# A change to a kernel

A Trainium2 kernel in Tile for eight cores. Each change is traced through the code before it is run; then its result is given, and at the end why.

## The inputs

From the reference program:

~~~python
D_MODEL = 1024
BATCH = 1
SEQ = 256
DEPTH = 2
GLA_HEADS = 4
GLA_DK = 32
GLA_DV = 64
GLA_LOWRANK = 16
GLA_GATE_TAU = 16.0
MOBA_HEADS = 8
MOBA_HD = 64
MOBA_BLOCK = 256
MOBA_TOPK = 3
MOBA_QCHUNK = 128
ROT_DIM = MOBA_HD // 4
ROPE_THETA = 500000.0
HGRN_HEADS = 4
HGRN_DK = 64
HGRN_DV = 64
LIN_CHUNK = 16
GLA_KW = GLA_HEADS * GLA_DK
GLA_VW = GLA_HEADS * GLA_DV
MOBA_W = MOBA_HEADS * MOBA_HD
HGRN_KW = HGRN_HEADS * HGRN_DK
HGRN_VW = HGRN_HEADS * HGRN_DV
MIX_WIDTH = GLA_VW + MOBA_W + HGRN_VW
IN_SPLITS = (GLA_KW, GLA_KW, GLA_VW, GLA_VW, GLA_LOWRANK,
             MOBA_W, MOBA_W, MOBA_W,
             HGRN_KW, HGRN_KW, HGRN_VW, HGRN_VW)
IN_COLS = sum(IN_SPLITS)
MOE_GROUPS = 4
MOE_EXPERTS_PER_GROUP = 4
MOE_N_EXPERTS = MOE_GROUPS * MOE_EXPERTS_PER_GROUP
MOE_TOPK = 2
MOE_FF = 512
NORM_EPS = 1e-6
kernel_name = 'hymba_style_gla_moba_hgrn2_hmoe'
_drawn_inputs = setup_float32
def setup_float32(seed: int = 0) -> dict:
    key = jax.random.key(0)
    ks = jax.random.split(key, 17)
    f32 = jnp.float32
    nrm = lambda k, shape, s: jax.random.normal(k, shape, f32) * s
    gain = lambda k, shape: 1.0 + 0.02 * jax.random.normal(k, shape, f32)
    return {
        'x': nrm(ks[0], (BATCH, SEQ, D_MODEL), 1.0),
        'attn_norm_g': gain(ks[1], (DEPTH, D_MODEL)),
        'w_in': nrm(ks[2], (DEPTH, D_MODEL, IN_COLS), D_MODEL ** -0.5),
        'gla_gk_w2': nrm(ks[3], (DEPTH, GLA_LOWRANK, GLA_KW), GLA_LOWRANK ** -0.5),
        'gla_gk_b': nrm(ks[4], (DEPTH, GLA_KW), 0.1),
        'gla_norm_g': gain(ks[5], (DEPTH, GLA_DV)),
        'moba_qnorm_g': gain(ks[6], (DEPTH, MOBA_HD)),
        'moba_knorm_g': gain(ks[7], (DEPTH, MOBA_HD)),
        'hgrn_lb_param': nrm(ks[8], (DEPTH, HGRN_KW), 1.0),
        'hgrn_norm_g': gain(ks[9], (DEPTH, HGRN_DV)),
        'w_out': nrm(ks[10], (DEPTH, MIX_WIDTH, D_MODEL), MIX_WIDTH ** -0.5),
        'ffn_norm_g': gain(ks[11], (DEPTH, D_MODEL)),
        'w_router_group': nrm(ks[12], (DEPTH, D_MODEL, MOE_GROUPS), D_MODEL ** -0.5),
        'w_router_expert': nrm(ks[13], (DEPTH, D_MODEL, MOE_N_EXPERTS), D_MODEL ** -0.5),
        'w_exp_gate': nrm(ks[14], (DEPTH, MOE_N_EXPERTS, D_MODEL, MOE_FF), D_MODEL ** -0.5),
        'w_exp_up': nrm(ks[15], (DEPTH, MOE_N_EXPERTS, D_MODEL, MOE_FF), D_MODEL ** -0.5),
        'w_exp_down': nrm(ks[16], (DEPTH, MOE_N_EXPERTS, MOE_FF, D_MODEL), MOE_FF ** -0.5),
    }
def setup_float32(seed=0):
    import zlib
    import numpy as np
    out = dict(_drawn_inputs(seed))
    spreads = {}
    factors = {'moba_qnorm_g': 4.238, 'moba_knorm_g': 6.873}
    for name, (base, spread) in spreads.items():
        noise = np.random.default_rng([zlib.crc32(name.encode()), seed]).standard_normal(out[name].shape)
        drawn = base * np.exp(spread * noise) if base else spread * noise
        out[name] = __import__('jax').numpy.asarray(drawn.astype(out[name].dtype))
    for name, factor in factors.items():
        out[name] = (out[name] * factor).astype(out[name].dtype)
    return out
def setup_inputs():
    return {k: jnp.asarray(v).astype(jnp.bfloat16) for k, v in setup_float32(0).items()}
~~~

## The kernel

This version passes the check below. Parts that the changes do not touch are left out, as marked.

~~~python
import numpy as np
import ml_dtypes
from concourse import mybir
import concourse.bass as bass
F32 = mybir.dt.float32
BF = mybir.dt.bfloat16
HF = mybir.dt.float16
ACT = mybir.ActivationFunctionType
ALU = mybir.AluOpType
AX = mybir.AxisListType
EX = ("core_a", "core_b", "hbm")
GROUPS = [list(range(8))]
EPS = 1e-6
C = 64
FLOOR = -80.0
ZZ, QQ, KF, MQ, MK, MV, VV, GG = [64 * i for i in range(8)]
def input_shard_spec():
    return {
        "w_exp_gate": (None, EX, None, None),
        "w_exp_up": (None, EX, None, None),
        "w_exp_down": (None, EX, None, None),
        "w_out": (None, None, EX),
        "w_router_group": (None, EX, None),
        "w_router_expert": (None, EX, None),
        "ffn_norm_g": (None, EX),
    }
def _tables():
    s = np.arange(128)[:, None]
    t = np.arange(128)[None, :]
    dec = np.zeros((128, 9, 128), np.float32)
    msk = np.zeros((128, 8, 128), np.float32)
    for l in range(7):
        h = 1 << l
        base = t - t % (2 * h)
        mid = base + h
        right = t >= mid
        dec[:, l, :] = np.where(right, (s >= mid) & (s <= t), (s > t) & (s < mid))
        msk[:, l, :] = (s // (2 * h) == t // (2 * h)) & (s % (2 * h) < h) & (t % (2 * h) >= h)
    dec[:, 7, :] = s > t
    dec[:, 8, :] = s <= t
    msk[:, 7, :] = s == t
    p = np.arange(128)
    mcol = np.zeros((128, 356), np.float32)
    for i in range(32):
        for slot, lv in enumerate((0, 1, 2, 3, 4, 7)):
            mcol[:, slot * 32 + i] = msk[p, lv, 32 * (p // 32) + i]
    mcol[:, 224:256] = msk[:, 5, 32:64]
    mcol[:, 256:320] = msk[:, 6, 64:128]
    mcol[:, 320:352] = msk[:, 5, 96:128]
    mcol[p, 352 + p // 32] = 1.0
    ident = (s == t).astype(np.float32)
    upper = (s < t).astype(np.float32)
    neg = np.where(t <= s, 0.0, -1e30).astype(np.float32)
    ht = np.concatenate([ident, upper, np.broadcast_to(np.arange(C)[None], (128, C)), mcol, dec.reshape(128, -1)], axis=1).astype(np.float16)
    bt = np.concatenate([ident, neg], axis=1).astype(ml_dtypes.bfloat16)
    inv = 500000.0 ** (-(np.arange(0, 16, 2, dtype=np.float32) / 16.0))
    ang = np.arange(256, dtype=np.float32)[:, None] * inv[None, :].astype(np.float32)
    cs, sn = np.cos(ang), np.sin(ang)
    cc = np.concatenate([cs, cs], 1).reshape(2, 128, 16).transpose(1, 0, 2).reshape(128, 32)
    ss = np.concatenate([-sn, sn], 1).reshape(2, 128, 16).transpose(1, 0, 2).reshape(128, 32)
    ft = np.concatenate([cc, ss], axis=1).astype(np.float32)
    co = np.zeros((8, 8 + 64), np.float32)
    for c in range(8):
        g = c < 4
# ... lines 65 to 68 left out
        if g:
            co[c, 8:8 + 32] = 1.0
    return ht, bt, ft, co
def kernel(tc, ins, outs):
    nc = tc.nc
# ... lines 74 to 84 left out
    def bcast(ap):
        return ap.partition_broadcast(128).rearrange("q a d -> q (a d)")
    with tc.sbuf_pool(name="sb", bufs=1) as sb, tc.psum_pool(name="ps", bufs=7) as ps, tc.psum_pool(name="pw", bufs=1) as pw:
        scratch = pw.tile([128, 512], F32, name="scratch")
        def bank(name, shape, dt=F32):
            return ps.tile(shape, dt, name=name, tag="bank")
        main = [True]
        NL = (1, 1)
        late = []
        def after(dma, inst):
            tc.add_manual_dep(dma.ins, inst.ins.name, mybir.DependencyInfo(mybir.DependencyClass.Sync, mybir.DependencyReason.DATA), reason="load pacing")
        def order(inst, prev):
            if not main[0]:
                return
            tc.add_manual_dep(inst.ins, prev.ins.name, mybir.DependencyInfo(mybir.DependencyClass.NoSync, mybir.DependencyReason.SCHED_ONLY), reason="issue order")
        table = [nc.scalar.preload_act_table_set("natural_log_exp_and_others")]
        xd = ins["x"][0].rearrange("(t p) d -> p t d", p=128)
        x_tm = sb.tile([128, 2, 1024], BF, name="x_tm", tag="x_tm")
        bt = sb.tile([128, bt_np.shape[1]], BF, name="bt")
        g8 = sb.tile([8, 128], BF, name="g8")
        co = sb.tile([128, 72], F32, name="co")
        w2 = sb.tile([16, 2, 32], BF, name="w2")
        ht = sb.tile([128, ht_np.shape[1]], HF, name="ht")
        ft = sb.tile([128, ft_np.shape[1]], F32, name="ft")
        NH = 256 + C + 356
        idh = ht[:, 0:128]
        upp = ht[:, 128:256]
        iota = ht[:, 256:256 + C]
        mskm = ht[:, 256 + C:256 + C + 352]
        blk = ht[:, 256 + C + 352:NH]
        decm = ht[:, NH:NH + 9 * 128]
        idb = bt[:, 0:128]
        neg = bt[:, 128:256]
        idf_t = sb.tile([128, 128], F32, name="idf")
        idf = idf_t[:]
        cosT = ft[:, 0:32].rearrange("p (t f) -> p t f", t=2)
# ... lines 121 to 123 left out
        W = [sb.tile([128, 8, 512], BF, name=f"w{l}") for l in range(2)]
        WL = [sb.tile([128, 8, 16], BF, name=f"wl{l}") for l in range(2)]
        WO = [sb.tile([128, 8, 128], BF, name=f"wo{l}") for l in range(2)]
        Wg = [[sb.tile([128, 8, 512], BF, name=f"wg{l}{e}") for e in range(2)] for l in range(2)]
        Wu = [[sb.tile([128, 8, 512], BF, name=f"wu{l}{e}") for e in range(2)] for l in range(2)]
        Wd = [[sb.tile([128, 4, 1024], BF, name=f"wd{l}{e}") for e in range(2)] for l in range(2)]
# ... lines 130 to 135 left out
        nrm = sb.tile([128, 4, 2, 64], BF, name="nrm")
        def load_norm(eng, i, nm):
            return eng.dma_start(out=nrm[:, i, :, :].rearrange("p l d -> p (l d)"), in_=bcast(ins[nm].rearrange("(o l) d -> o (l d)", o=1)))
        load_norm(nc.scalar, 0, "moba_qnorm_g")
# ... lines 140 to 149 left out
        def load_attn(l, cols):
            wi = ins["w_in"][l].rearrange("(k p) n -> p k n", p=128)
            r = []
            for col in cols:
                if col is None:
                    r.append(nc.sync.dma_start(out=WL[l][:], in_=wi[:, :, 768:784]))
                else:
                    r.append(nc.sync.dma_start(out=W[l][:, :, col:col + 64], in_=wi[:, :, bass.ds(offs[col], 64)]))
            return r
        def load_out(l):
            wod = ins["w_out"][l]
            return [
                nc.sync.dma_start(out=WO[l][0:64, 0:4, :], in_=wod[0:256, :].rearrange("(r p) n -> p r n", p=64)),
                nc.sync.dma_start(out=WO[l][0:64, 4:8, :], in_=wod[768:1024, :].rearrange("(r p) n -> p r n", p=64)),
                nc.sync.dma_start(out=WO[l][64:128, :, :], in_=wod[256:768, :].rearrange("(r p) n -> p r n", p=64)),
            ]
        def load_expert(l, e, which):
            r = []
            for nm, t, kt in (("w_exp_gate", Wg, 8), ("w_exp_up", Wu, 8), ("w_exp_down", Wd, 4)):
                if nm[6] not in which:
                    continue
                src = ins[nm][l, e].rearrange("(k p) n -> p k n", p=128)
                for hf in range(2):
                    sl = slice(hf * kt // 2, (hf + 1) * kt // 2)
                    r.append(nc.sync.dma_start(out=t[l][e][:, sl, :], in_=src[:, sl, :]))
            return r
        def snap(k):
            offs[k] = nc.sync.snap(offs[k])
# ... lines 178 to 184 left out
        gb = sb.tile([128, 2, 32], BF, name="gb")
        lbp = sb.tile([128, 2, 64], BF, name="lbp")
# ... lines 187 to 189 left out
        for k in (MQ, MK, MV, VV, GG):
            snap(k)
            load_attn(0, (k,))
        gd.append(nc.gpsimd.dma_start(out=ht[:, 0:NH], in_=ht_d[:, 0:NH]))
        gd.append(nc.gpsimd.dma_start(out=ft[:], in_=ft_d[:, :]))
        gd.append(load_norm(nc.gpsimd, 2, "gla_norm_g"))
        gd.append(load_norm(nc.gpsimd, 3, "hgrn_norm_g"))
        for p, d in zip(gd, gd[1:]):
            order(d, p)
        nc.sync.dma_start(out=lbp[:], in_=ins["hgrn_lb_param"][:, bass.ds(nc.sync.snap(head * 64), 64)].partition_broadcast(128))
        xs = sb.tile([128, 2, 128], BF, name="xs")
        nc.vector.tensor_copy(xs[:], x_tm[:, :, bass.ds(vp * 128, 128)])
        load_out(0)
        rb = sb.tile([128, 2, 20], BF, name="rb")
        nc.sync.dma_start(out=rb[:, :, 0:4], in_=ins["w_router_group"].rearrange("l p n -> p l n"))
        nc.sync.dma_start(out=rb[:, :, 4:20], in_=ins["w_router_expert"].rearrange("l p n -> p l n"))
        gf = sb.tile([128, 2], BF, name="gf")
        for i in range(2):
            nc.sync.dma_start(out=gf[:, i:i + 1], in_=ins["ffn_norm_g"][i].unsqueeze(1))
        ga = sb.tile([128, 1], BF, name="ga")
        nc.sync.dma_start(out=ga[:], in_=ins["attn_norm_g"][1, bass.ds(pid * 128, 128)].unsqueeze(1))
        load_expert(0, 0, "gu")
        late.append(load_expert(0, 1, "gu")[2:] + load_expert(0, 0, "d") + load_expert(0, 1, "d"))
        ones_h = sb.tile([128, 256], HF, name="ones_h")
        nc.vector.memset(ones_h[:], 1.0)
        ones_b = sb.tile([128, 1], BF, name="ones_b")
        nc.vector.memset(ones_b[:], 1.0)
        def rsqrt(out, in_, scale):
            i = nc.scalar.activation(out, in_, ACT.Ln, bias=EPS, scale=scale)
            order(i, table[0])
            return nc.scalar.activation(out, out, ACT.Exp, scale=-0.5)
        def exchange(*parts):
            with tc.collective(replica_groups=GROUPS, shared_outs=[d for d, _, _ in parts], sems=len(parts)) as cc:
                incs = [cc.remote_dma_broadcast_einops(d, s, remote_sem=cc.sems[i], **kw) for i, (d, s, kw) in enumerate(parts)]
                for i, (d, s, kw) in enumerate(parts):
                    cc.wait_inc(cc.sems[i], incs[i], acquire=[d])
        def warm(n, prev, wait=None, eng=None):
            for _ in range(n if main[0] else 0):
                i = (eng or nc.tensor).matmul(scratch[:, 0:256], lhsT=ones_h[:, 0:128], rhs=ones_h[:], start=True, stop=True)
                if prev is not None:
                    order(i, prev)
                if wait is not None:
                    after(i, wait)
        def bc3(ap, t=2):
            return ap.unsqueeze(1).to_broadcast([128, t, ap.shape[-1]])
        def prepare(l):
            w = W[l]
            w2m = sb.tile([16, 64], BF, name=f"w2m{l}")
# ... lines 238 to 242 left out
            wlTs = sb.tile([16, 8, 128], BF, name=f"wlTs{l}", tag="wlTs")
# ... lines 244 to 248 left out
        class Queue:
            def __init__(self, eng):
                self.eng, self.prev = eng, None
            def __getattr__(self, op):
                def call(*a, **k):
                    i = getattr(self.eng, op)(*a, **k)
                    if self.prev is not None:
                        order(i, self.prev)
                    self.prev = i
                    return i
                return call
        consts = []
        class Held:
            def __init__(self, hold):
                self.hold = hold
            def __getattr__(self, op):
                def call(*a, **k):
                    i = getattr(nc.gpsimd, op)(*a, **k)
                    if self.hold is not None:
                        order(i, self.hold)
                    return i
                return call
        def constants(l, hold=None):
            pool = Held(hold)
            zqb = sb.tile([128, 128], F32, name=f"zqb{l}")
            (nc.vector if l == 0 else pool).memset(zqb[:], 0.0)
            (nc.vector if l == 0 else pool).tensor_scalar(zqb[:, 0:32], gb[:, l, :], isG, None, op0=ALU.mult)
            ch = sb.tile([128, 64], F32, name=f"ch{l}")
            if l == 0:
                pool.memset(ch[:], 1.0)
                pool.tensor_scalar(ch[:], ch[:], isH, None, op0=ALU.mult)
            qkg = sb.tile([128, 128], F32, name=f"qkg{l}")
            pool.tensor_scalar(qkg[:, 0:64], nrm[:, 0, l, :], 0.125, None, op0=ALU.mult)
            pool.tensor_copy(qkg[:, 64:128], nrm[:, 1, l, :])
            ln_g = sb.tile([128, 64], F32, name=f"ln_g{l}")
            lt = sb.tile([128, 64], F32, name=f"ln_t{l}")
            wr = sb.tile([128, 20], F32, name=f"wr{l}")
            gff = sb.tile([128, 1], F32, name=f"gff{l}")
            fills.append((lt, ln_g, wr, gff))
            return zqb, ch, qkg, ln_g, wr, gff
        fills = []
        def constants2(l, hold=None):
            lt, ln_g, wr, gff = fills[l]
            pool = Held(hold)
            pool.tensor_scalar(lt[:], nrm[:, 2, l, :], isG, None, op0=ALU.mult)
            pool.tensor_scalar(ln_g[:], nrm[:, 3, l, :], isH, None, op0=ALU.mult)
            pool.tensor_tensor(ln_g[:], ln_g[:], lt[:], op=ALU.add)
            pool.tensor_copy(wr[:], rb[:, l, :])
            pool.tensor_copy(gff[:], gf[:, l:l + 1])
        lb = sb.tile([128, 64], F32, name="lb")
        def lower_bound(hold, hold_act):
            ch = consts[1][1]
            i = nc.gpsimd.tensor_tensor(lb[:], lbp[:, 0, :], lbp[:, 1, :], op=ALU.subtract)
            order(i, hold)
            nc.gpsimd.tensor_scalar(lb[:], lb[:], 80.0, None, op0=ALU.min)
            order(nc.scalar.activation(lb[:], lb[:], ACT.Exp), hold_act)
            nc.scalar.activation(lb[:], lb[:], ACT.Ln, bias=1.0)
            i = nc.scalar.activation(lb[:], lb[:], ACT.Exp, scale=-1.0)
            nc.gpsimd.tensor_scalar(ch[:], lb[:], -1.0, 1.0, op0=ALU.mult, op1=ALU.add)
            nc.gpsimd.tensor_scalar(ch[:], ch[:], isH, None, op0=ALU.mult)
            nc.gpsimd.tensor_scalar(lb[:], lb[:], isH, None, op0=ALU.mult)
            return i
        ssq_in = sb.tile([128, 2], F32, name="ssq_in")
        xres0 = sb.tile([128, 256], F32, name="xres0")
        gaf = sb.tile([128, 1], F32, name="gaf")
        cmax = sb.tile([128, 2], F32, name="cmax")
        g0 = sb.tile([128, 8], F32, name="g0")
        w2f_t = sb.tile([16, 128], BF, name="w2f")
        w2f = w2f_t
        nc.vector.memset(w2f[:], 0.0)
        def network():
# ... lines 320 to 326 left out
            xT0 = sb.tile([128, 8, 256], HF, name=f"xT0{sfx}", tag="all4")
# ... lines 328 to 342 left out
            if main[0]:
                scr = sb.tile([128, 1024], BF, name="scr", tag="hs")
# ... lines 345 to 349 left out
            for l in range(2):
                def T(name, shape, dt=F32, tag=None):
                    return sb.tile(shape, dt, name=f"{name}_{l}{sfx}", tag=tag or name)
# ... lines 353 to 355 left out
                pe, dv, ac, pl = (Queue(q) for q in (nc.tensor, nc.vector, nc.scalar, nc.gpsimd))
                def project(o, w0, n, ts=(0, 1), last=True):
                    for t in ts:
                        for k in range(8):
                            pe.matmul(o[:, t, :], lhsT=xT[:, k, t * 128:(t + 1) * 128], rhs=W[l][:, k, w0:w0 + n], start=(k == 0), stop=(last and k == 7))
# ... lines 361 to 363 left out
                    def low_rank(t):
                        pu = bank(f"pu{t}{sfx}", [16, 128])
                        o = slice(t * 128, (t + 1) * 128)
                        for k in range(8):
                            pe.matmul(pu[:], lhsT=WL[0][:, k, :], rhs=xT[:, k, o], start=(k == 0), stop=(k == 7))
                        ac.copy(us[:, o], pu[:])
# ... lines 370 to 391 left out
                X = T("X", [128, 2, 128])
# ... lines 393 to 395 left out
                def head(t):
                    dv.scalar_tensor_tensor(X[:, t, :], pm[:, t, :], rstd[:, t:t + 1], qkg[:], op0=ALU.mult, op1=ALU.mult)
                def key(t):
                    dv.scalar_tensor_tensor(kfm[:, t, :], pk[:, t, :], rstd[:, t:t + 1], cmask, op0=ALU.mult, op1=ALU.mult)
# ... lines 400 to 418 left out
                kk = T("kk", [128, 2, 64])
                pl.tensor_tensor(kk[:], zc[:, :, 0:64], L1[:, :, 0:64], op=ALU.add)
                mss = T("mss", [128, 2, 2])
                msq = T("msq", [128, 2, 128])
# ... lines 423 to 425 left out
                rp = T("rp", [128, 2, 2, 16])
                rq = T("rq", [128, 2, 2, 16])
                pl.tensor_tensor(rp[:], X4[:, :, :, 0:16], cosT.unsqueeze(2).to_broadcast([128, 2, 2, 16]), op=ALU.mult)
                pl.tensor_tensor(rq[:, :, :, 0:8], X4[:, :, :, 8:16], sinT[:, :, 0:8].unsqueeze(2).to_broadcast([128, 2, 2, 8]), op=ALU.mult)
                pl.tensor_tensor(rq[:, :, :, 8:16], X4[:, :, :, 0:8], sinT[:, :, 8:16].unsqueeze(2).to_broadcast([128, 2, 2, 8]), op=ALU.mult)
                pl.tensor_tensor(X4[:, :, :, 0:16], rp[:], rq[:], op=ALU.add)
                if l == 0 and main[0]:
                    constants2(0, pl.prev)
                qk = T("qk", [128, 2, 2, 64], HF)
                dv.tensor_tensor(kk[:], kk[:], bc3(ch[:]), op=ALU.mult)
                dv.tensor_scalar(sq_[:], sq_[:], isH, qG, op0=ALU.mult, op1=ALU.add)
                dv.tensor_tensor(qk[:, :, 0, :], kk[:], kfm[:], op=ALU.add)
                dv.tensor_tensor(qk[:, :, 1, :], zq[:, :, 64:128], sq_[:], op=ALU.mult)
                dv.tensor_reduce(mss[:], msq[:].rearrange("p t (a b) -> p t a b", b=64), axis=AX.X, op=ALU.add)
                dps = [bank(f"dec{l}{sfx}0", [128, 512]), bank(f"dec{l}{sfx}1", [128, 384])]
                for c, (c0, c1) in enumerate(((0, 512), (512, 896))):
                    for t in range(2):
                        pe.matmul(dps[c][64 * t:64 * t + 64, :], lhsT=la[:, t, :], rhs=decm[:, c0:c1], start=True, stop=True)
                E = T("E", [128, 7, 128], HF)
                ac.activation(E[:, 0:4, :], dps[0][:].rearrange("p (l i) -> p l i", i=128), ACT.Exp, scale=tau)
                dpx = bank(f"decx{l}{sfx}", [64, 256])
                tp = bank(f"tp{l}{sfx}", [128, 3, 128], HF)
                for a in (0, 1):
                    for t in range(2):
                        pe.transpose(tp[64 * t:64 * t + 64, a, :], qk[:, t, a, :], idh)
                for t in range(2):
                    pe.matmul(dpx[:, t * 128:(t + 1) * 128], lhsT=la[:, t, :], rhs=decm[:, 896 + t * 128:1024 + t * 128], start=True, stop=True)
                pb = bank(f"pb{l}{sfx}", [128, 2, 192])
                project(pb, MV, 192)
                ac.activation(mss[:], mss[:], ACT.Ln, bias=EPS, scale=1.0 / 64)
                ac.activation(mss[:], mss[:], ACT.Exp, scale=-0.5)
                ac.activation(E[:, 4:7, :], dps[1][:].rearrange("p (l i) -> p l i", i=128), ACT.Exp, scale=tau)
                Ex = T("Ex", [64, 2, 128], HF)
                ac.activation(Ex[:], dpx[:].rearrange("p (l i) -> p l i", i=128), ACT.Exp, scale=tau[0:64, :])
                qkT = T("qkT", [128, 3, 128], HF)
                dv.tensor_copy(qkT[:, 0:2, :], tp[:, 0:2, :])
                pe.transpose(tp[0:64, 2, :], qk[:, 1, 1, :], idh)
                QS = T("QS", [128, 7, 128], HF)
                base = qkT[:, 0:2, :]
                for lv in (5, 6, 0, 1, 2, 3, 4):
                    h = 1 << lv
                    src = bass.AP(base.tensor, base.offset, [list(base.ap[0]), [128 + h, 2], [2 * h, 64 // h], [1, h]])
                    (pl if lv >= 5 else dv).tensor_copy(QS[:, lv, :].rearrange("p (b x h) -> p x b h", x=2, h=h), src)
                qkn = T("qkn", [128, 2, 128], HF)
                dv.tensor_tensor(qkn[:].rearrange("p t (a b) -> p t a b", b=64), X4, mss[:].unsqueeze(3).to_broadcast([128, 2, 2, 64]), op=ALU.mult)
                TL = T("TL", [128, 7, 128], HF)
                dv.tensor_tensor(TL[:, 0:4, :], E[:, 0:4, :], QS[:, 0:4, :], op=ALU.mult)
                dv.tensor_tensor(TL[:, 4:7, :], E[:, 4:7, :], QS[:, 4:7, :], op=ALU.mult)
                dv.tensor_copy(qkT[0:64, 2, :], tp[0:64, 2, :])
                R = T("R", [128, 2, 64])
                vb = T("vb", [128, 2, 128], HF)
                for t in range(2):
                    ac.activation(vb[:, t, :], pb[:, t, 0:128], ACT.Copy, scale=rstd[:, t:t + 1])
                mtp = bank(f"mtp{l}{sfx}", [64, 2, 256], HF)
                for t in range(2):
                    for a in range(2):
                        pe.transpose(mtp[:, a, t * 128:(t + 1) * 128], qkn[:, t, a * 64:(a + 1) * 64], idh)
                warm(2, None, eng=pe)
                mT = T("mT", [64, 2, 256], HF)
                ac.copy(mT[:], mtp[:])
                TX = T("TX", [64, 2, 128], HF)
                dv.tensor_tensor(TX[:, 0, :], Ex[:, 0, :], qkT[0:64, 0, :], op=ALU.mult)
                dv.tensor_tensor(TX[:, 1, :], Ex[:, 1, :], qkT[0:64, 2, :], op=ALU.mult)
                for t in range(2):
                    dv.tensor_scalar(R[:, t, :], pb[:, t, 128:192], rstd[:, t:t + 1], None, op0=ALU.mult)
                gs = T("gs", [128, 2, 64])
                pl.tensor_scalar(gs[:], R[:], FLOOR, None, op0=ALU.max)
                ac.activation(gs[:], gs[:], ACT.Exp, scale=-1.0)
                SM = [T(f"SM{t}", [128, 352], HF) for t in range(2)]
                SD = [T(f"SD{t}", [128, 32], HF) for t in range(2)]
                SF = [T(f"SF{t}", [128, 4, 32], HF) for t in range(2)]
                gg = T("gg", [128, 2, 64])
                SX = T("SXs", [128, 128], HF)
                mix = T("mix", [128, 2, 128], HF)
                pr = T("pr", [128, 384], HF)
                psm = T("psm", [128, 2])
                mxn = T("mxn", [128, 2])
                def linear_scores(t):
                    sp = bank(f"S{l}{sfx}{t}", [128, 352])
                    h = slice(64 * t, 64 * t + 64)
                    for lv in range(5):
                        for b in range(4):
                            o = slice(32 * b, 32 * b + 32)
                            pe.matmul(sp[o, 32 * lv:32 * lv + 32], lhsT=TL[h, lv, o], rhs=TL[h, lv, o], start=True, stop=True)
                    for b in range(4):
                        o = slice(32 * b, 32 * b + 32)
                        pe.matmul(sp[o, 160:192], lhsT=qkT[h, 0, o], rhs=qkT[h, 1, o], start=True, stop=True)
                    pe.matmul(sp[:, 192:256], lhsT=TL[h, 5, :], rhs=TL[h, 5, 0:64], start=True, stop=True)
                    pe.matmul(sp[:, 320:352], lhsT=TL[h, 5, :], rhs=TL[h, 5, 96:128], start=True, stop=True)
                    pe.matmul(sp[:, 256:320], lhsT=TL[h, 6, :], rhs=TL[h, 6, 64:128], start=True, stop=True)
                    dv.tensor_tensor(SM[t][:], sp[:], mskm, op=ALU.mult)
                def linear_combine(t, ex):
                    with nc.allow_low_precision("one nonzero term per sum"):
                        dv.tensor_reduce(SD[t][:], SM[t][:, 0:192].rearrange("p (l i) -> p i l", i=32), axis=AX.X, op=ALU.add)
                    ex.tensor_tensor(SF[t][:], SD[t][:].unsqueeze(1).to_broadcast([128, 4, 32]), blk.unsqueeze(2).to_broadcast([128, 4, 32]), op=ALU.mult)
                linear_scores(0)
                for t in range(2):
                    n = 128 * (t + 1)
                    sc = bank(f"sc{l}{sfx}{t}", [128, 256])
                    o = sc[:, 0:n]
                    pe.matmul(o, lhsT=mT[:, 0, t * 128:(t + 1) * 128], rhs=mT[:, 1, 0:n], start=True, stop=False)
                    pe.matmul(sc[:, n - 128:n], lhsT=idb, rhs=neg, start=False, stop=True)
                    if t == 1:
                        linear_combine(0, pl)
                    dv.tensor_reduce(mxn[:, t:t + 1], o, axis=AX.X, op=ALU.max, negate=True)
                    ac.activation(pr[:, 128 * t:128 * t + n], o, ACT.Exp, bias=mxn[:, t:t + 1], accum_out=psm[:, t:t + 1])
                    if t == 0:
                        ac.activation(gs[:], gs[:], ACT.Ln, bias=1.0)
                ac.activation(gs[:], gs[:], ACT.Exp, scale=-1.0)
                sxp = bank(f"SX{l}{sfx}", [128, 128])
                pe.matmul(sxp[:], lhsT=TX[:, 0, :], rhs=TX[:, 1, :], start=True, stop=True)
                ac.copy(SX[:], sxp[:])
                linear_scores(1)
                warm(3, None, eng=pe)
                linear_combine(1, dv)
                pl.tensor_tensor(gg[:], R[:], gs[:], op=ALU.mult)
                ggi = pl.tensor_tensor(gg[:], gg[:], bc3(ln_g[:]), op=ALU.mult)
                dv.reciprocal(psm[:], psm[:])
                oss = T("oss", [128, 2])
# ... lines 545 to 547 left out
                OB = []
                def linear_values(t):
                    op = bank(f"O{l}{sfx}{t}", [128, 64])
                    v = vb[:, t, 64:128]
                    if t == 1:
                        pe.matmul(op[:], lhsT=SX[:], rhs=vb[:, 0, 64:128], start=True, stop=False)
                    pe.matmul(op[:], lhsT=SF[t][:].rearrange("p b i -> p (b i)"), rhs=v, start=(t == 0), stop=False)
                    pe.matmul(op[96:128, :], lhsT=SM[t][:, 320:352], rhs=v, start=False, stop=False)
                    pe.matmul(op[:], lhsT=SM[t][:, 192:320], rhs=v, start=False, stop=True)
                    ac.activation(osc[:], op[:], ACT.Square, scale=0.125, accum_out=oss[:, t:t + 1])
                    OB.append(op)
                linear_values(0)
                for b in range(3):
                    pti = pe.transpose(pt[:, b, :], pr[:, b * 128:(b + 1) * 128], idh)
                dv.tensor_copy(pT[:], pt[:])
                linear_values(1)
                ob = bank(f"ob{l}{sfx}", [128, 2, 64])
                pe.matmul(ob[:, 0, :], lhsT=pT[:, 0, :], rhs=vb[:, 0, 0:64], start=True, stop=True)
                for b in range(2):
                    obi = pe.matmul(ob[:, 1, :], lhsT=pT[:, 1 + b, :], rhs=vb[:, b, 0:64], start=(b == 0), stop=(b == 1))
                mixf = lambda t: dv.scalar_tensor_tensor(mix[:, t, 0:64], OB[t][:], oss[:, t:t + 1], gg[:, t, :], op0=ALU.mult, op1=ALU.mult)
                ac.activation(oss[:], oss[:], ACT.Ln, bias=EPS)
# ... lines 570 to 573 left out
                mixf(1)
                warm(2, obi)
                mxp = bank(f"mxp{l}{sfx}", [128, 2, 128], HF)
                for t in range(2):
# ... lines 578 to 612 left out
                for t in range(2):
                    nc.tensor.matmul(e2f[:, t, :], lhsT=xg[:, t * 128:(t + 1) * 128], rhs=wr[:], start=True, stop=True)
                nc.vector.tensor_copy(pay2[:], e2f[:])
                for t in range(2):
                    nc.tensor.matmul(e2s[:, t:t + 1], lhsT=sq[:, t * 128:(t + 1) * 128], rhs=ones_b[:], start=True, stop=True)
                nc.vector.tensor_copy(pay2s[:], e2s[:])
                for t in range(2):
                    e2i = nc.tensor.transpose(e2t[:, t, :], xgh[:, t * 128:(t + 1) * 128], idh)
                nc.scalar.copy(pay2x[:], e2t[:])
                all2 = T("all2", [128, 8, 2, 128], HF)
                all2l = T("all2l", [128, 8, 2, 20])
                all2s = T("all2s", [128, 8, 2])
                exchange(
                    (all2l[:], pay2[:], dict(repeat="R p t f -> S p R t f")),
                    (all2s[:], pay2s[:], dict(repeat="R p t -> S p R t")),
                    (all2[:], pay2x[:], dict(repeat="R p t f -> S p R t f")),
                )
                warm(18, e2i)
                if l == 0:
                    x1g = T("x1g", [128, 256])
                    if main[0]:
                        nc.gpsimd.tensor_scalar(x1g[:], x1[:], gaf[:], None, op0=ALU.mult)
                dv = Queue(nc.vector)
                le = T("le", [128, 2, 4])
                st_i = dv.tensor_reduce(le[:], all2l[:, :, :, bass.ds(v_group * 4 + 4, 4)].rearrange("p r t f -> p t f r"), axis=AX.X, op=ALU.add)
                if main[0]:
                    for d in late[l][NL[l]:]:
                        after(d, st_i)
                stg = T("stg", [128, 2, 4])
# ... lines 642 to 664 left out
                dv.tensor_reduce(m1[:], le[:], axis=AX.X, op=ALU.max)
                dv.tensor_tensor(wt[:], mk[:], rs2[:].unsqueeze(2).to_broadcast([128, 2, 2]), op=ALU.mult)
                pps = bank(f"pos{l}{sfx}", [128, 2, 2])
                nc.tensor.matmul(pps[:, 0, :], lhsT=upp, rhs=mk[:, 0, :], start=True, stop=True)
                nc.tensor.matmul(pps[:, 1, :], lhsT=upp, rhs=mk[:, 1, :], start=True, stop=False)
                ppi = nc.tensor.matmul(pps[:, 1, :], lhsT=ones_h[:, 0:128], rhs=mk[:, 0, :], start=False, stop=True)
                warm(12, ppi)
                nblk = 1 if main[0] else 256 // C
                if nblk > 1:
                    posc = T("posc", [128, 2, 2])
                    nc.vector.tensor_copy(posc[:], pps[:])
                for b in range(nblk):
                    posb = pps
                    if nblk > 1:
                        pob = sb.tile([128, 2, 2], F32, name=f"pob{l}{sfx}{b}", tag="pob")
                        nc.vector.tensor_scalar(pob[:], posc[:], float(-C * b), None, op0=ALU.add)
                        posb = pob
                    def T(name, shape, dt=F32, tag=None):
                        return sb.tile(shape, dt, name=f"{name}_{l}{sfx}{b}", tag=tag or name)
                    PH = T("PH", [128, 2, 2, C], HF)
                    dv.tensor_tensor(PH[:], iota.unsqueeze(1).unsqueeze(1).to_broadcast([128, 2, 2, C]), posb[:].unsqueeze(3).to_broadcast([128, 2, 2, C]), op=ALU.is_equal)
                    PG = T("PG", [128, 2, 2, C], HF)
                    def place(out, weight):
                        dv.tensor_tensor(out[:], PH[:], weight[:].unsqueeze(3).to_broadcast([128, 2, 2, C]), op=ALU.mult)
                    place(PG, wt)
                    if b == 0:
                        dv.tensor_tensor(dd[:, :, 0:4], d4[:], rs2b, op=ALU.mult)
# ... lines 692 to 694 left out
                        ddx = nc.scalar.activation(dd[:], dd[:], ACT.Exp)
                    hs = T("hs", [128, 8, 128], HF)
                    for c in range(4):
                        hp = bank(f"hp{l}{sfx}{b}{c}", [128, 2, 128])
                        for i in range(2):
                            for t in range(2):
                                nc.tensor.matmul(hp[:, i, :], lhsT=all2[:, 2 * c + i, t, :], rhs=PG[:, t].rearrange("p e c -> p (e c)"), start=(t == 0), stop=(t == 1))
                        if c % 2 == 0:
                            hsi = nc.scalar.copy(hs[:, 2 * c:2 * c + 2, :], hp[:])
                        else:
                            dv.tensor_copy(hs[:, 2 * c:2 * c + 2, :], hp[:])
                    if b == 0:
                        if l == 0 and main[0]:
                            consts.append(constants(1, st_i))
                            constants2(1, st_i)
                            lbx = lower_bound(st_i, hsi)
                        if main[0]:
                            table[0] = nc.scalar.preload_act_table_set("silu_and_others")
                            order(table[0], ddx)
                            order(table[0], hsi)
                            if l == 0:
                                order(table[0], lbx)
                        dv.tensor_tensor(dd[:, :, 4:8], dd[:, :, 4:8], sel[:], op=ALU.mult)
                        sg = T("sg", [128, 2, 2])
                        dv.tensor_reduce(sg[:], dd[:].rearrange("p t (a b) -> p t a b", b=4), axis=AX.X, op=ALU.add)
                        den = T("den", [128, 2])
                        dv.scalar_tensor_tensor(den[:], sg[:, :, 1], 1e-30, sg[:, :, 0], op0=ALU.max, op1=ALU.mult)
                        dv.reciprocal(den[:], den[:])
                        own = T("own", [128, 2, 2], HF)
                        dv.tensor_tensor(own[:], dd[:, :, bass.ds(v_first + 4, 2)], den[:].unsqueeze(2).to_broadcast([128, 2, 2]), op=ALU.mult)
                    PC = T("PC", [128, 2, 2, C], HF)
                    place(PC, own)
                    pct = bank(f"pct{l}{sfx}{b}", [128, 2, 128], HF)
                    for t in range(2):
                        nc.tensor.transpose(pct[:, t, :], PC[:, t].rearrange("p e c -> p (e c)"), idh)
                    PCT = T("PCT", [128, 256], HF)
                    pcti = nc.vector.tensor_copy(PCT[:], pct[:].rearrange("p t d -> p (t d)"))
                    at = T("at", [128, 2, 4, C], HF)
                    sl_ = T("silu", [128, 2, 4, C])
                    for e, f0, nf in ((0, 0, 4), (1, 0, 2), (1, 2, 2)):
                        gp = bank(f"gp{l}{sfx}{b}{e}{f0}", [128, nf, C])
                        up = bank(f"up{l}{sfx}{b}{e}{f0}", [128, nf, C])
                        for dst, w in ((gp, Wg[l][e]), (up, Wu[l][e])):
                            for f in range(f0, f0 + nf):
                                for k in range(8):
                                    nc.tensor.matmul(dst[:, f - f0, :], lhsT=w[:, k, f * 128:(f + 1) * 128], rhs=hs[:, k, e * C:(e + 1) * C], start=(k == 0), stop=(k == 7))
                        sil = nc.scalar.activation(sl_[:, e, f0:f0 + nf], gp[:], ACT.Silu)
                        order(sil, table[0])
                        nc.vector.tensor_tensor(at[:, e, f0:f0 + nf], sl_[:, e, f0:f0 + nf], up[:], op=ALU.mult)
                    if l == 0 and main[0]:
                        table[0] = nc.scalar.preload_act_table_set("natural_log_exp_and_others")
                        order(table[0], sil)
                    ys = T("ys", [128, 8, 128], HF)
                    yps = [bank(f"yps{l}{sfx}{b}{dh}", [128, 4, 128]) for dh in range(2)]
                    for e in range(2):
                        for dh in range(2):
                            for f in range(4):
                                ydi = nc.tensor.matmul(yps[dh][e * C:(e + 1) * C].rearrange("p a b -> p (a b)"), lhsT=at[:, e, f, :], rhs=Wd[l][e][:, f, dh * 512:(dh + 1) * 512], start=(f == 0), stop=(f == 3))
                    ysi = nc.vector.tensor_copy(ys[:, 0:4, :], yps[0][:])
                    nc.scalar.copy(ys[:, 4:8, :], yps[1][:])
                    allP = T("allP", [128, 8, 256], HF, tag="all1")
                    all3 = T("all3", [128, 8, 128], HF)
                    exchange((allP[:], PCT[:], dict(repeat="R p f -> S p R f")), (all3[:], ys[:], dict(rearrange="R p S f -> S p R f")))
                    if b + 1 < nblk:
                        xap = bank(f"xap{l}{sfx}{b}", [128, 256])
                        for r in range(8):
                            nc.tensor.matmul(xap[:], lhsT=all3[:, r, :], rhs=allP[:, r, :], start=(r == 0), stop=(r == 7))
                        nc.vector.tensor_tensor(x1[:], x1[:], xap[:], op=ALU.add)
                if l == 0 and nblk > 1:
# ... lines 764 to 831 left out
        cm1 = sb.tile([128, 1], F32, name="cm1")
        nc.vector.tensor_tensor(cm1[:], cmax[:, 0:1], cmax[:, 1:2], op=ALU.max)
        cmi = sb.tile([128, 1], mybir.dt.int32, name="cmi")
# ... lines 835 to 840 left out
~~~

## The check

Each version is built for the chip and then run in the instruction-level simulator with its race detector on. The run must end, and the outputs must be finite and agree with the reference within bounds. A version can fail by a data race, a semaphore race, a deadlock, NaN or inf, wrong values, a read of memory that it has not written, or a refusal by the build. The simulator fills memory that was never written with NaN and refuses most reads of bytes that still belong to an earlier tile. Tile gives a tile its slot at its first write; tiles of one tag take their slots in the order in which the code first writes them, while other ready work may be reordered; a deadlock over slots is found when the kernel is built. The race detector takes semaphore waits and drains, with what follows from them, as order. Queue order serves between TensorE's matmuls and transposes, except in the row-tile case below; on another engine it does not order a compute instruction's write after an earlier compute instruction's read, whatever the distance. It also counts as data races, when nothing orders them, two engines on one PSUM bank and 32-partition quadrant, reads included; two matmuls from different row tiles of one tiling mode into one bank and quadrant; and two Pool instructions in which different Q7 cores both read or both write the same 16 partitions, the cores being counted from each operand's start partition. A wait on an engine's compute instruction covers its earlier compute instructions. Most reads of SBUF or PSUM bytes last written under another tensor's name are refused, padding included.

## Change 1, to the kernel above

~~~diff
--- before.py
+++ after.py
@@ -40,14 +40,14 @@
     dec[:, 8, :] = s <= t
     msk[:, 7, :] = s == t
     p = np.arange(128)
-    mcol = np.zeros((128, 356), np.float32)
+    mcol = np.zeros((128, 324), np.float32)
     for i in range(32):
         for slot, lv in enumerate((0, 1, 2, 3, 4, 7)):
             mcol[:, slot * 32 + i] = msk[p, lv, 32 * (p // 32) + i]
     mcol[:, 224:256] = msk[:, 5, 32:64]
-    mcol[:, 256:320] = msk[:, 6, 64:128]
-    mcol[:, 320:352] = msk[:, 5, 96:128]
-    mcol[p, 352 + p // 32] = 1.0
+    mcol[0:64, 256:320] = msk[0:64, 6, 64:128]
+    mcol[64:128, 256:320] = msk[64:128, 5, 64:128]
+    mcol[p, 320 + p // 32] = 1.0
     ident = (s == t).astype(np.float32)
     upper = (s < t).astype(np.float32)
     neg = np.where(t <= s, 0.0, -1e30).astype(np.float32)
@@ -89,7 +89,7 @@
         def bank(name, shape, dt=F32):
             return ps.tile(shape, dt, name=name, tag="bank")
         main = [True]
-        NL = (1, 1)
+        NL = (2, 1)
         late = []
         def after(dma, inst):
             tc.add_manual_dep(dma.ins, inst.ins.name, mybir.DependencyInfo(mybir.DependencyClass.Sync, mybir.DependencyReason.DATA), reason="load pacing")
@@ -106,12 +106,12 @@
         w2 = sb.tile([16, 2, 32], BF, name="w2")
         ht = sb.tile([128, ht_np.shape[1]], HF, name="ht")
         ft = sb.tile([128, ft_np.shape[1]], F32, name="ft")
-        NH = 256 + C + 356
+        NH = 256 + C + 324
         idh = ht[:, 0:128]
         upp = ht[:, 128:256]
         iota = ht[:, 256:256 + C]
-        mskm = ht[:, 256 + C:256 + C + 352]
-        blk = ht[:, 256 + C + 352:NH]
+        mskm = ht[:, 256 + C:256 + C + 320]
+        blk = ht[:, 256 + C + 320:NH]
         decm = ht[:, NH:NH + 9 * 128]
         idb = bt[:, 0:128]
         neg = bt[:, 128:256]
@@ -209,7 +209,8 @@
         ga = sb.tile([128, 1], BF, name="ga")
         nc.sync.dma_start(out=ga[:], in_=ins["attn_norm_g"][1, bass.ds(pid * 128, 128)].unsqueeze(1))
         load_expert(0, 0, "gu")
-        late.append(load_expert(0, 1, "gu")[2:] + load_expert(0, 0, "d") + load_expert(0, 1, "d"))
+        e1 = load_expert(0, 1, "gu")
+        late.append(e1[1:] + load_expert(0, 0, "d") + load_expert(0, 1, "d"))
         ones_h = sb.tile([128, 256], HF, name="ones_h")
         nc.vector.memset(ones_h[:], 1.0)
         ones_b = sb.tile([128, 1], BF, name="ones_b")
@@ -429,8 +430,6 @@
                 pl.tensor_tensor(rq[:, :, :, 0:8], X4[:, :, :, 8:16], sinT[:, :, 0:8].unsqueeze(2).to_broadcast([128, 2, 2, 8]), op=ALU.mult)
                 pl.tensor_tensor(rq[:, :, :, 8:16], X4[:, :, :, 0:8], sinT[:, :, 8:16].unsqueeze(2).to_broadcast([128, 2, 2, 8]), op=ALU.mult)
                 pl.tensor_tensor(X4[:, :, :, 0:16], rp[:], rq[:], op=ALU.add)
-                if l == 0 and main[0]:
-                    constants2(0, pl.prev)
                 qk = T("qk", [128, 2, 2, 64], HF)
                 dv.tensor_tensor(kk[:], kk[:], bc3(ch[:]), op=ALU.mult)
                 dv.tensor_scalar(sq_[:], sq_[:], isH, qG, op0=ALU.mult, op1=ALU.add)
@@ -445,6 +444,7 @@
                 ac.activation(E[:, 0:4, :], dps[0][:].rearrange("p (l i) -> p l i", i=128), ACT.Exp, scale=tau)
                 dpx = bank(f"decx{l}{sfx}", [64, 256])
                 tp = bank(f"tp{l}{sfx}", [128, 3, 128], HF)
+                warm(6, None, eng=pe)
                 for a in (0, 1):
                     for t in range(2):
                         pe.transpose(tp[64 * t:64 * t + 64, a, :], qk[:, t, a, :], idh)
@@ -459,7 +459,6 @@
                 ac.activation(Ex[:], dpx[:].rearrange("p (l i) -> p l i", i=128), ACT.Exp, scale=tau[0:64, :])
                 qkT = T("qkT", [128, 3, 128], HF)
                 dv.tensor_copy(qkT[:, 0:2, :], tp[:, 0:2, :])
-                pe.transpose(tp[0:64, 2, :], qk[:, 1, 1, :], idh)
                 QS = T("QS", [128, 7, 128], HF)
                 base = qkT[:, 0:2, :]
                 for lv in (5, 6, 0, 1, 2, 3, 4):
@@ -471,7 +470,6 @@
                 TL = T("TL", [128, 7, 128], HF)
                 dv.tensor_tensor(TL[:, 0:4, :], E[:, 0:4, :], QS[:, 0:4, :], op=ALU.mult)
                 dv.tensor_tensor(TL[:, 4:7, :], E[:, 4:7, :], QS[:, 4:7, :], op=ALU.mult)
-                dv.tensor_copy(qkT[0:64, 2, :], tp[0:64, 2, :])
                 R = T("R", [128, 2, 64])
                 vb = T("vb", [128, 2, 128], HF)
                 for t in range(2):
@@ -480,9 +478,11 @@
                 for t in range(2):
                     for a in range(2):
                         pe.transpose(mtp[:, a, t * 128:(t + 1) * 128], qkn[:, t, a * 64:(a + 1) * 64], idh)
-                warm(2, None, eng=pe)
+                pe.transpose(tp[0:64, 2, :], qk[:, 1, 1, :], idh)
+                warm(3, None, eng=pe)
                 mT = T("mT", [64, 2, 256], HF)
                 ac.copy(mT[:], mtp[:])
+                dv.tensor_copy(qkT[0:64, 2, :], tp[0:64, 2, :])
                 TX = T("TX", [64, 2, 128], HF)
                 dv.tensor_tensor(TX[:, 0, :], Ex[:, 0, :], qkT[0:64, 0, :], op=ALU.mult)
                 dv.tensor_tensor(TX[:, 1, :], Ex[:, 1, :], qkT[0:64, 2, :], op=ALU.mult)
@@ -490,8 +490,10 @@
                     dv.tensor_scalar(R[:, t, :], pb[:, t, 128:192], rstd[:, t:t + 1], None, op0=ALU.mult)
                 gs = T("gs", [128, 2, 64])
                 pl.tensor_scalar(gs[:], R[:], FLOOR, None, op0=ALU.max)
+                if l == 0 and main[0]:
+                    constants2(0, pl.prev)
                 ac.activation(gs[:], gs[:], ACT.Exp, scale=-1.0)
-                SM = [T(f"SM{t}", [128, 352], HF) for t in range(2)]
+                SM = [T(f"SM{t}", [128, 320], HF) for t in range(2)]
                 SD = [T(f"SD{t}", [128, 32], HF) for t in range(2)]
                 SF = [T(f"SF{t}", [128, 4, 32], HF) for t in range(2)]
                 gg = T("gg", [128, 2, 64])
@@ -501,7 +503,7 @@
                 psm = T("psm", [128, 2])
                 mxn = T("mxn", [128, 2])
                 def linear_scores(t):
-                    sp = bank(f"S{l}{sfx}{t}", [128, 352])
+                    sp = bank(f"S{l}{sfx}{t}", [128, 320])
                     h = slice(64 * t, 64 * t + 64)
                     for lv in range(5):
                         for b in range(4):
@@ -511,8 +513,8 @@
                         o = slice(32 * b, 32 * b + 32)
                         pe.matmul(sp[o, 160:192], lhsT=qkT[h, 0, o], rhs=qkT[h, 1, o], start=True, stop=True)
                     pe.matmul(sp[:, 192:256], lhsT=TL[h, 5, :], rhs=TL[h, 5, 0:64], start=True, stop=True)
-                    pe.matmul(sp[:, 320:352], lhsT=TL[h, 5, :], rhs=TL[h, 5, 96:128], start=True, stop=True)
-                    pe.matmul(sp[:, 256:320], lhsT=TL[h, 6, :], rhs=TL[h, 6, 64:128], start=True, stop=True)
+                    pe.matmul(sp[0:64, 256:320], lhsT=TL[h, 6, 0:64], rhs=TL[h, 6, 64:128], start=True, stop=True)
+                    pe.matmul(sp[64:128, 256:320], lhsT=TL[h, 5, 64:128], rhs=TL[h, 5, 64:128], start=True, stop=True)
                     dv.tensor_tensor(SM[t][:], sp[:], mskm, op=ALU.mult)
                 def linear_combine(t, ex):
                     with nc.allow_low_precision("one nonzero term per sum"):
@@ -552,7 +554,6 @@
                     if t == 1:
                         pe.matmul(op[:], lhsT=SX[:], rhs=vb[:, 0, 64:128], start=True, stop=False)
                     pe.matmul(op[:], lhsT=SF[t][:].rearrange("p b i -> p (b i)"), rhs=v, start=(t == 0), stop=False)
-                    pe.matmul(op[96:128, :], lhsT=SM[t][:, 320:352], rhs=v, start=False, stop=False)
                     pe.matmul(op[:], lhsT=SM[t][:, 192:320], rhs=v, start=False, stop=True)
                     ac.activation(osc[:], op[:], ACT.Square, scale=0.125, accum_out=oss[:, t:t + 1])
                     OB.append(op)
@@ -627,7 +628,7 @@
                     (all2s[:], pay2s[:], dict(repeat="R p t -> S p R t")),
                     (all2[:], pay2x[:], dict(repeat="R p t f -> S p R t f")),
                 )
-                warm(18, e2i)
+                warm(12, e2i)
                 if l == 0:
                     x1g = T("x1g", [128, 256])
                     if main[0]:
@@ -668,7 +669,7 @@
                 nc.tensor.matmul(pps[:, 0, :], lhsT=upp, rhs=mk[:, 0, :], start=True, stop=True)
                 nc.tensor.matmul(pps[:, 1, :], lhsT=upp, rhs=mk[:, 1, :], start=True, stop=False)
                 ppi = nc.tensor.matmul(pps[:, 1, :], lhsT=ones_h[:, 0:128], rhs=mk[:, 0, :], start=False, stop=True)
-                warm(12, ppi)
+                warm(8, ppi)
                 nblk = 1 if main[0] else 256 // C
                 if nblk > 1:
                     posc = T("posc", [128, 2, 2])
@@ -698,11 +699,12 @@
                         hp = bank(f"hp{l}{sfx}{b}{c}", [128, 2, 128])
                         for i in range(2):
                             for t in range(2):
-                                nc.tensor.matmul(hp[:, i, :], lhsT=all2[:, 2 * c + i, t, :], rhs=PG[:, t].rearrange("p e c -> p (e c)"), start=(t == 0), stop=(t == 1))
+                                hpi = nc.tensor.matmul(hp[:, i, :], lhsT=all2[:, 2 * c + i, t, :], rhs=PG[:, t].rearrange("p e c -> p (e c)"), start=(t == 0), stop=(t == 1))
                         if c % 2 == 0:
                             hsi = nc.scalar.copy(hs[:, 2 * c:2 * c + 2, :], hp[:])
                         else:
                             dv.tensor_copy(hs[:, 2 * c:2 * c + 2, :], hp[:])
+                    warm(5, hpi)
                     if b == 0:
                         if l == 0 and main[0]:
                             consts.append(constants(1, st_i))
@@ -724,11 +726,6 @@
                         dv.tensor_tensor(own[:], dd[:, :, bass.ds(v_first + 4, 2)], den[:].unsqueeze(2).to_broadcast([128, 2, 2]), op=ALU.mult)
                     PC = T("PC", [128, 2, 2, C], HF)
                     place(PC, own)
-                    pct = bank(f"pct{l}{sfx}{b}", [128, 2, 128], HF)
-                    for t in range(2):
-                        nc.tensor.transpose(pct[:, t, :], PC[:, t].rearrange("p e c -> p (e c)"), idh)
-                    PCT = T("PCT", [128, 256], HF)
-                    pcti = nc.vector.tensor_copy(PCT[:], pct[:].rearrange("p t d -> p (t d)"))
                     at = T("at", [128, 2, 4, C], HF)
                     sl_ = T("silu", [128, 2, 4, C])
                     for e, f0, nf in ((0, 0, 4), (1, 0, 2), (1, 2, 2)):
@@ -737,7 +734,13 @@
                         for dst, w in ((gp, Wg[l][e]), (up, Wu[l][e])):
                             for f in range(f0, f0 + nf):
                                 for k in range(8):
-                                    nc.tensor.matmul(dst[:, f - f0, :], lhsT=w[:, k, f * 128:(f + 1) * 128], rhs=hs[:, k, e * C:(e + 1) * C], start=(k == 0), stop=(k == 7))
+                                    gui = nc.tensor.matmul(dst[:, f - f0, :], lhsT=w[:, k, f * 128:(f + 1) * 128], rhs=hs[:, k, e * C:(e + 1) * C], start=(k == 0), stop=(k == 7))
+                        if e == 0:
+                            pct = bank(f"pct{l}{sfx}{b}", [128, 2, 128], HF)
+                            for t in range(2):
+                                order(nc.tensor.transpose(pct[:, t, :], PC[:, t].rearrange("p e c -> p (e c)"), idh), gui)
+                            PCT = T("PCT", [128, 256], HF)
+                            pcti = nc.vector.tensor_copy(PCT[:], pct[:].rearrange("p t d -> p (t d)"))
                         sil = nc.scalar.activation(sl_[:, e, f0:f0 + nf], gp[:], ACT.Silu)
                         order(sil, table[0])
                         nc.vector.tensor_tensor(at[:, e, f0:f0 + nf], sl_[:, e, f0:f0 + nf], up[:], op=ALU.mult)
~~~

### Trace

1. The hunks, in order.
 - `_tables`: `mcol` goes from 356 to 324 columns. Columns 256:320 now hold level 6 in rows 0:64 and level 5 in rows 64:128, and the block columns move to 320:324.
 - `NL` becomes `(2, 1)`.
 - `NH`, `mskm` and `blk` are re-cut in `ht`.
 - `late[0]` gains one DMA at its head.
 - `constants2(0, pl.prev)` moves from after the rotary ops to after the `gs` clamp.
 - `warm(6)` is added before the `tp` transposes.
 - The transpose into `tp[0:64, 2, :]` and its copy move later, and `warm(2)` becomes 3.
 - `SM` and the bank `sp` shrink to 320 columns. Two matmuls are re-cut and the `op[96:128]` matmul goes.
 - Warm counts change (18 to 12, 12 to 8), and `warm(5, hpi)` is new.
 - `pct`, `PCT` and `pcti` move into the gate/up loop under `if e == 0`.

2. Table widths. `ht_np` concatenates 128 + 128 + 64 + 324 = 644 columns before `dec`. `NH = 256 + 64 + 324 = 644`. `mskm` covers 320:640 and `blk` covers 640:644, which are `mcol` 0:320 and 320:324. `decm` starts at 644, where `dec` starts. Both assignments have 64 by 64 on each side. Part of `_tables` and the second `ht` load are left out; the printed load uses `ht[:, 0:NH]`. The indices agree.

3. Does the merged mask keep every score? Levels 0 to 4 and 7 sit in columns 0:192 as before. For targets 0:64, columns 192:224 are zero, and 224:256 carry level 5 for targets 32:64. For targets 64:128, level 6 is nonzero only for sources 0:64, and that half is kept in rows 0:64. Level 5 there is nonzero only for sources 64:96 with targets 96:128, inside rows 64:128. The two supports share no row, so one 64-column block holds both.
 The removed matmul added `SM[t][:, 320:352]` into outputs 96:128. The remaining `lhsT=SM[t][:, 192:320]` now maps column 64 + j to target 64 + j with both levels in it. For source 70 and target 100, column 256 + 36 = 292 holds the level 5 term, counted once. For source 10 and target 100 the same column holds level 6. The sum equals the old one.

4. Are all of `sp`'s 320 columns written? Five levels by four blocks fill 0:160 on all partitions, the `qkT` matmuls fill 160:192, and the full one fills 192:256. `sp[0:64, 256:320]` takes `lhsT=TL[h, 6, 0:64]` (M = 64) and N = 64. `sp[64:128, 256:320]` takes `TL[h, 5, 64:128]`, the same shape. Nothing is left for the mask multiply to read as NaN. The unmasked products, for example source 100 with target 70, are products of the same `TL` values that the old wider matmul formed, and the mask zeroes them.

5. Can these matmuls collide or spoil each other's bits? For given `t`, every operand starts at partition 64t, so all share one row tile. The outputs start at partitions 0 and 64, two column tiles. The Trainium skill (PSUM page) says that different column tiles may access a bank at once on disjoint partitions, and that different row tiles may not. Each matmul is a complete `start=True` group, and the skill says `first_mm` clears bits, not data, so earlier columns survive. In `op`, the group still opens with `start=(t == 0)` on `SF`, or with `SX` for t = 1, and closes on the last matmul. No conflict follows.

6. Load pacing. `load_expert(0, 1, "gu")` returns gate0, gate1, up0, up1. The old list was up0, up1, then four down loads, paced from index 1. The new one is gate1, up0, up1, then the same four, paced from index 2. Either way up1 and the four down loads wait on `st_i`, which reads `all2l` and needs no expert weight. Other uses of `late` are left out. Could gate1 be read before it lands? Its write of `Wg[0][1]` is still tracked before the gate matmuls, so added or missing pacing cannot let it be read before it lands.

7. `constants2(0)` writes `lt`, `ln_g`, `wr` and `gff` on Pool. Does any reader lie between the old and the new place? Every line between them is printed, and none names these tiles. The first printed reader is `bc3(ln_g[:])` in `ggi`, after the new place; `wr` is read in the router. `pl.prev` is then the `gs` clamp, and the hold edge points backwards. The inputs `nrm`, `rb` and `gf` are loaded earlier. The in-place `ln_g` chain is tracked by tile.

8. The third transpose. Writer: `pe.transpose(tp[0:64, 2, :], ...)`, now after the four `mtp` transposes. Reader: `dv.tensor_copy(qkT[0:64, 2, :], ...)`, still before `TX[:, 1, :]`. In between, `linear_scores` reads only `qkT` slots 0 and 1. DVE's read of `tp[:, 0:2, :]` shares the bank and quadrants with this PE write; both name the one tile, and same-bank accesses of two engines within a tensor are serialized. The transpose writes 128 contiguous two-byte elements, all aligned pairs.
 Slots: `tp` now cannot be freed before `mtp` has one. From dec0 on come dec0, dec1, tp, decx, pb and mtp, six of seven. The first score bank is the seventh, and dec0, dec1 and decx are freed by ACT exponentials that wait on nothing later. The DVE copy waits for PE, which waits for `mtp`, which needs `qkn`, issued earlier on DVE. The chain has no loop. Tiles before dec0 are partly left out; nothing printed reads one past this point.

9. Warm matmuls. They write `scratch[:, 0:256]`, a bank of its own, from `ones_h`, set once by memset; all use K = 128 and M = 128, one row tile. `hpi` is assigned in each c, i, t trip, and its order edge is backwards. With `main[0]` false the range is empty.

10. `pct`. The triples (0,0,4), (1,0,2), (1,2,2) meet `e == 0` once, so `PCT` exists before `exchange`. `gui` is the last up matmul of that trip. `PC` needs `own`, which needs `dd`, `den` and the `hs` copies through DVE's queue, none of which needs SiLU or a later bank. Slot order is now gp0, up0, pct, gp1, up1: three live banks at `pct`, with the `hp` banks freed by copies already queued. `pcti` reads `pct` on DVE, and DVE's multiply into `at` waits only on ACT and `up`. The table load waits on `ddx`, `hsi` and `lbx`, not on `pct`. No cycle appears. A left-out use of `pcti` after the loop would still find the name.

11. The riskiest new access is the pair into `sp[:, 256:320]`, closed by the shared row start 64t and by the two disjoint mask supports. Next is the longer life of `tp`, closed by the count of six banks. No printed line yields a failure, and the residue is the left-out pacing and bank lines. The forecast is a pass.

Verdict before the run: it passes the check (chance of passing: 88 in 100).

### Result

The version passed the check.

## Why change 1 passed

A near version read memory that it had not written, or went out of bounds:

~~~text
concourse.bass_interp.WorkerFailure: Worker process crashed during simulation: 1 (exit code 1), 2 (exit code 1), 3 (exit code 1), 4 (exit code 1), 5 (exit code 1), 6 (exit code 1), 7 (exit code 1), 8 (exit code 1)
Worker 1 raised RuntimeError: Attempt to read data for psum tensor tp0_394 (id: 14) accessed memory that's uninitialized
(The other workers' errors are in this exception's `raised`, and on stderr.)
~~~

From that version to this one:

~~~diff
--- before.py
+++ after.py
@@ -471,5 +471,4 @@
                 dv.tensor_tensor(TL[:, 0:4, :], E[:, 0:4, :], QS[:, 0:4, :], op=ALU.mult)
                 dv.tensor_tensor(TL[:, 4:7, :], E[:, 4:7, :], QS[:, 4:7, :], op=ALU.mult)
-                dv.tensor_copy(qkT[0:64, 2, :], tp[0:64, 2, :])
                 R = T("R", [128, 2, 64])
                 vb = T("vb", [128, 2, 128], HF)
@@ -484,4 +483,5 @@
                 mT = T("mT", [64, 2, 256], HF)
                 ac.copy(mT[:], mtp[:])
+                dv.tensor_copy(qkT[0:64, 2, :], tp[0:64, 2, :])
                 TX = T("TX", [64, 2, 128], HF)
                 dv.tensor_tensor(TX[:, 0, :], Ex[:, 0, :], qkT[0:64, 0, :], op=ALU.mult)
~~~

The place most easily broken is slot 2 of `tp`. The change moves `pe.transpose(tp[0:64, 2, :], qk[:, 1, 1, :], idh)`, the only writer of those bytes, down past the four `mtp` transposes. Its one reader, `dv.tensor_copy(qkT[0:64, 2, :], tp[0:64, 2, :])`, has to move too. Here it stands after `ac.copy(mT[:], mtp[:])`, below the transpose and above `TX[:, 1, :]`, which uses `qkT[0:64, 2, :]`.

The near version differs only in that copy: it stayed after the `TL` multiplies, above the transpose. The run refused it: `tp0_394` "accessed memory that's uninitialized". The tensor is `tp` in layer 0. The deciding rule: Tile derives dependencies from the history of accesses as traced, so a read traced before its write gets no wait on that write; the later write is ordered after the read instead. The earlier `tp[:, 0:2, :]` copy is unaffected, since both those slots are already written.

The score merge holds as well. `mskm` keeps level 6 only in rows 0:64 of columns 256:320 and level 5 only in rows 64:128, and the two re-cut matmuls write both halves of `sp[:, 256:320]`, so `SM[t][:, 192:320]` carries every term of the removed `op[96:128, :]` matmul.

On a chip. No chip run of this version is shown, and a pass in the simulator leaves that open.

The trace in hindsight. The forecast was right. Step 8 decided it: it named writer and reader of slot 2 and found the reader still later.

Step 4 is false where it says the unmasked products are "products of the same `TL` values that the old wider matmul formed", with source 100 and target 70. The old level 5 matmuls covered targets 0:64 and 96:128, so level 5 at target 70 is a new product; it is finite and the mask zeroes it. Step 8 is false in "In between, `linear_scores` reads only `qkT` slots 0 and 1": `linear_scores(0)` is called after the moved copy and after `TX`.

The pass settles the doubts about slots before `dec0`, left-out `late` uses and the left-out part of `_tables`.

To carry over. When a change moves a write of part of a tile later in Tile code, check that every read of that part moved below it, since a read traced first gets no wait on the write.
